# A change to a kernel

A Trainium2 kernel in raw Bass. Each change is traced through the code before it is run; then its result is given, and at the end why.

## The inputs

From the reference program:

~~~python
D_MODEL = 1024
BATCH = 1
SEQ = 1024
DEPTH = 1
GLA_HEADS = 4
GLA_KEY_DIM = D_MODEL // 2
GLA_VALUE_DIM = D_MODEL
GLA_HEAD_K = GLA_KEY_DIM // GLA_HEADS
GLA_HEAD_V = GLA_VALUE_DIM // GLA_HEADS
GATE_RANK = 16
GATE_NORMALIZER = 16.0
CHUNK = 64
POOL_GROUPS = 4
POOL_WIDTH = D_MODEL // 2
POOL_GROUP_W = POOL_WIDTH // POOL_GROUPS
POOL_OUT_GROUP_W = D_MODEL // POOL_GROUPS
POOL_WINDOWS = (2, 4, 8, 16)
N_BRANCHES = 2
D_FF = -(-8 * D_MODEL // (3 * 256)) * 256
IN_WIDTH = 2 * GLA_KEY_DIM + 2 * GLA_VALUE_DIM + 2 * GATE_RANK + POOL_WIDTH + N_BRANCHES * D_MODEL
EPS = 1e-6
ML_HEADS = 4
ML_QK = 64
ML_V = 128
ML_CONV = 4
ML_CHUNK = 64
MLA_HEADS = 8
MLA_NOPE = 64
MLA_ROPE = 32
MLA_V = 64
MLA_Q_RANK = 256
MLA_KV_RANK = 128
ROPE_THETA = 10000.0
Q_BLOCK = 128
D_FF_2 = 4 * D_MODEL
ML_WIDTH = ML_HEADS * ML_V
MLA_WIDTH = MLA_HEADS * MLA_V
MIX_WIDTH = ML_WIDTH + MLA_WIDTH
QK_COLS = 2 * ML_HEADS * ML_QK
GATE_COLS = 2 * ML_HEADS
_drawn_inputs = setup_inputs
def setup_inputs(seed=0):
    out = dict(first_inputs(seed))
    for name, value in second_inputs(seed + 1).items():
        if name != "x":
            out[name + "_2"] = value
    return out
def setup_inputs(seed=0):
    import zlib
    import numpy as np
    out = dict(_drawn_inputs(seed))
    spreads = {}
    factors = {'b_decay_fwd': 3.6,
     'b_decay_bwd': 3.493,
     'conv_b_2': 23.009,
     'q_norm_2': 6.955,
     'kv_norm_2': 4.3,
     'ml_head_norm_2': 8.0}
    for name, (base, spread) in spreads.items():
        noise = np.random.default_rng([zlib.crc32(name.encode()), seed]).standard_normal(out[name].shape)
        drawn = base * np.exp(spread * noise) if base else spread * noise
        out[name] = jnp.asarray(drawn.astype(out[name].dtype))
    for name, factor in factors.items():
        out[name] = (out[name] * factor).astype(out[name].dtype)
    return out
~~~

## The kernel

This version passes the check below. Parts that the changes do not touch are left out, as marked.

~~~python
import itertools
from contextlib import ExitStack
import concourse.bass as bass
from concourse import mybir
ALU = mybir.AluOpType
ACT = mybir.ActivationFunctionType
AX = mybir.AxisListType
F32 = mybir.dt.float32
F32R = mybir.dt.float32r
I32 = mybir.dt.int32
BF16 = mybir.dt.bfloat16
P = 128
# ... lines 13 to 53 left out
N_INP = len(IN_PAIRS)
IN_LAST = N_INP - 1
IN_ORDER = (0, 1, 2, 3, 4, 5, 6)
IN_FIRST = (0, 4, 3, 1, 2, 5, 6)
IN_SEQ = [(p, r) for r in IN_FIRST for p in range(2)] + [(p, r) for p in range(2, N_INP) for r in IN_ORDER]
IN_AT = {pr: m for m, pr in enumerate(IN_SEQ)}
N_IN_SEQ = len(IN_SEQ)
# ... lines 61 to 153 left out
SEMS = ("in_sum in_hi in_lo in_product in_first in_post t_fresh t_gained "
# ... lines 155 to 169 left out
LATER = {"sw_sum": ("z_log", 24), "sw_hi": ("e_ready", 32), "sw_lo": ("state_step", 56),
# ... lines 171 to 178 left out
         "latent_hi": ("in_hi", N_IN_SEQ),
         "latent_lo": ("in_lo", N_IN_SEQ),
         "q_copied": ("in_first", N_INP),
         "q_a": ("in_sum", 4 * N_INP),
         "mixm_hi": ("in_product", N_IN_SEQ),
# ... lines 184 to 197 left out
def two_block_kernel(nc, A, out):
# ... lines 199 to 224 left out
    with ctx:
# ... lines 226 to 350 left out
        def load_unit(sp, u, src, nk=KT, parts=None):
# ... lines 352 to 403 left out
        def mm_unit(pe, u, xhi, xlo, nk=KT, wait_k=None, pair=None, to=None, ks=None, w=None, begin=True, end=True,
# ... lines 405 to 411 left out
            ks = ks or tuple(range(nk))
# ... lines 413 to 505 left out
        def store_dve(dve, u, first, before, pair=None):
# ... lines 507 to 516 left out
        B2 = tuple(n + (N_IN - 1) // 2 for n in BEFORE_MIDS)
        ALL_IN = tuple(16 * n for n in B2)
# ... lines 519 to 555 left out
                pe.wait_ge(S["x_loaded"][h], 16)
                for k in range(KT):
                    n = h * KT + k
                    if n >= 4:
                        pe.wait_ge(S["xt_ev"], n - 3)
                    bank = PS[n % 4 // 2][:, n % 2 * HALF:n % 2 * HALF + HALF]
                    for c in range(4):
                        tr = pe.transpose(bank[:, c * P:(c + 1) * P],
                                          xin[:, 4 * h + c, k * P:(k + 1) * P], ident[:, :])
                    tr.then_inc(S["xt_tr"], 1)
        def start_act(act):
            for h in range(2):
                if h == 1:
                    act.wait_ge(S["vec_t"], 1)
                    act.activation(cols[:, :], PS[2][:, 0:NVEC], ACT.Copy).then_inc(S["cols_ready"], 1)
                for k in range(KT):
                    n = h * KT + k
                    act.wait_ge(S["xt_tr"], n + 1)
                    act.activation(acc[:, k, h * HALF:(h + 1) * HALF],
                                   PS[n % 4 // 2][:, n % 2 * HALF:n % 2 * HALF + HALF], ACT.Copy)\
                       .then_inc(S["xt_ev"], 1)
            act.wait_ge(S["xt_ev"], 2 * KT)
            act.dma_start(tile_of(x_d, 0, KT), acc[:, :, :]).then_inc(S["x_spilled"], 16)
            act.wait_ge(S["cols_ready"], 1)
        LR0 = 3072
        REST0 = LR0 + 32
        def part(t, i, j):
            return t[:, 4 * i:4 * i + 4, j * HALF:(j + 1) * HALF]
        T_OF = {3: 0, 1: 1, 2: 2, 5: 3}
        thi, tlo = ophi[:4], oplo[:4]
        t1, t2, t3, t4 = fresh[0], fresh[3], fresh[2], fresh[3]
        def piece(k, j):
            return acc[:, k, j * HALF:(j + 1) * HALF]
        in_firsts = [piece(0, 1), piece(4, 1)]
        in_u2 = [piece(0, 0), piece(5, 0)]
        in_u3 = piece(4, 0)
        in_sums = [(piece(2, 1), piece(3, 1), piece(5, 1)), (piece(1, 1), piece(6, 1), piece(7, 1))]
        in_out = [dict(zip(IN_OUTS, (piece(2, 0), piece(3, 0), piece(1, 0), piece(1, 1)))),
                  dict(zip(IN_OUTS, (piece(6, 0), piece(7, 0), piece(7, 1), piece(6, 1))))]
        in_raw = [raw[:, :, :].rearrange("p i (k c) -> p i k c", k=KT),
                  stage[:, :, :].rearrange("p i (k c) -> p i k c", k=KT)]
        def in_bank(p, r):
            return PS[2 * (p % 2) + (r in (1, 2, 5))][:, (r in (2, 5, 3, 6)) * HALF:(r in (2, 5, 3, 6)) * HALF + HALF]
        def in_ring(t, m):
            return t[:, 1 - m % 4 // 2, m % 2 * HALF:m % 2 * HALF + HALF]
        def in_landed(p):
            return S["w_landed"][p % 2], 32 * (p // 2 + 1) + (0 if p % 2 else LANDED[U_IN])
        def in_blocks(p):
            t = in_raw[p % 2]
            return [t[:, i, k:k + 4, :].rearrange("p k c -> p (k c)") for i in (0, 1) for k in (0, 4)]
        def in_sums_of(p):
            return in_sums[p if p < 2 else 0]
        def in_block(p, r):
            a11, a12, a21, a22 = in_blocks(p)
            s1, s2, s3 = in_sums_of(p)
            return (a11, s2, s3, s1, a12, a22, s2)[r]
        def in_pair_load(sp, p):
            if p == 0:
                sp.wait_ge(S["w_split"], 1)
            if p >= 2:
                sp.wait_ge(S["in_lo"], IN_AT[p - 2, 6] + 1)
            for i, c in enumerate(IN_PAIRS[p]):
                sp.dma_start(in_raw[p % 2][:, i, :, :], w_in[:, :, c * P:(c + 1) * P]).then_inc(S["w_landed"][p % 2], 16)
        def in_store(sp, p, what):
            sp.wait_ge(S["in_post"], IN_POST[p, what if what == "11" else what + "s"])
            i, j = int(what[0]) - 1, int(what[1]) - 1
            c = IN_PAIRS[p][i]
            sp.dma_start(proj[c * P:(c + 1) * P, j * HALF:(j + 1) * HALF], in_out[p % 2][what])\
              .then_inc(S["stored"][p % 2], 16)
        def in_sp(sp):
            load_unit(sp, Step(U_IN), w_in[:, :, LR0:LR0 + P])
            in_pair_load(sp, 1)
            in_pair_load(sp, 0)
            for p in range(N_INP):
                if p + 2 < N_INP:
                    in_pair_load(sp, p + 2)
                in_store(sp, p, "22")
                if p == IN_LAST:
                    sp.wait_ge(S["in_lo"], N_IN_SEQ)
                    sp.dma_start(gv, tile_of(proj, 8, 2)).then_inc(S["v_loaded"], 16)
                in_store(sp, p, "11")
                if p == IN_LAST - 1:
                    sp.wait_ge(S["in_lo"], IN_AT[p, 6] + 1)
                    for u in (MID0, MID0 + 1):
                        mid_weights(sp, u)
                in_store(sp, p, "21")
                in_store(sp, p, "12")
                if p == IN_LAST - 1:
                    sp.wait_ge(S["stored"][0], IN_STORED)
                    sp.dma_start(gq, proj[0:P, :]).then_inc(S["qk_loaded"], 16)
                    sp.dma_start(gk, proj[4 * P:5 * P, :]).then_inc(S["qk_loaded"], 16)
        def in_sum(pool, p, which):
            a11, a12, a21, a22 = in_blocks(p)
            s1, s2, s3 = in_sums_of(p)
            if which == 1:
                pool.wait_ge(*in_landed(p))
                if p >= 2:
                    pool.wait_ge(S["in_lo"], IN_AT[p - 1 if p > 2 else 0, 3] + 1)
                pool.tensor_tensor(s1, a21, a22, ALU.add).then_inc(S["in_sum"], 1)
            elif which == 2:
                pool.wait_ge(S["in_sum"], IN_SUM[p, 1])
                if p == 1:
                    pool.wait_ge(S["t_fresh"], 2)
                if p >= 2:
                    pool.wait_ge(S["in_lo"], IN_AT[p - 1 if p > 2 else 0, 6] + 1)
                pool.tensor_tensor(s2, s1, a11, ALU.subtract).then_inc(S["in_sum"], 1)
            elif which == 3:
                if p == 0:
                    pool.wait_ge(S["t_fresh"], 2)
                if p >= 2:
                    pool.wait_ge(S["in_lo"], IN_AT[p - 1 if p > 2 else 0, 2] + 1)
                pool.tensor_tensor(s3, a21, a11, ALU.subtract).then_inc(S["in_sum"], 1)
            else:
                pool.wait_ge(S["in_sum"], IN_SUM[p, 2])
                pool.wait_ge(S["in_lo"], IN_AT[p, 1] + 1)
                pool.tensor_tensor(s2, a12, s2, ALU.subtract).then_inc(S["in_sum"], 1)
        def in_hi(act, m):
            p, r = IN_SEQ[m]
            act.wait_ge(*in_landed(p))
            if r in IN_SUM_OF:
                act.wait_ge(S["in_sum"], IN_SUM[p, IN_SUM_OF[r]])
            if m >= 4:
                act.wait_ge(S["in_product"], m - 3)
# ... lines 679 to 685 stand in the diff
                eng.wait_ge(S["in_lo"], m)
            eng.tensor_tensor(in_ring(wlo, m), in_block(*IN_SEQ[m]), in_ring(whi, m).bitcast(F32), ALU.subtract)\
# ... lines 688 to 694 stand in the diff
            for which in (1, 2, 3, 4):
# ... lines 696 to 703 stand in the diff
                pe.wait_ge(S["in_post"], IN_POST[p - 2, "12"])
            if r == 4:
                pe.wait_ge(S["in_first"], p + 1)
            if r == 5:
                pe.wait_ge(S["in_post"], IN_POST[p, "u3"])
            if r == 6:
                pe.wait_ge(S["in_post"], IN_POST[p, "22"])
            if (p, r) == (0, 1):
                pe.wait_ge(S["rstd_ready"], NORM_AT["mix"] + 1)
            if (p, r) == (1, 1):
                pe.wait_ge(S["unit_out"][0], 1)
            pe.wait_ge(S["in_lo"], m + 1)
            if r in T_OF:
                pe.wait_ge(S["lo_ready"], KT + T_OF[r] + 1)
                hi, lo = thi[T_OF[r]], tlo[T_OF[r]]
            else:
                pe.wait_ge(S["lo_ready"], KT)
                hi, lo = [part(t, *{0: (0, 0), 4: (1, 0), 6: (1, 1)}[r]) for t in (h1hi, h1lo)]
            out = in_bank(p, r)
            opens = r in ((0, 1, 2, 3))
            for k in range(4):
                wh, wl = in_ring(whi, m)[:, k * P:(k + 1) * P], in_ring(wlo, m)[:, k * P:(k + 1) * P]
                for i, (w, x) in enumerate(((wh, hi), (wh, lo), (wl, hi))):
                    mm = pe.matmul(out, w, x[:, k, :], start=(opens and k == 0 and i == 0), stop=(k == 3 and i == 2),
                                   skip_group_check=not opens)
            mm.then_inc(S["in_product"], 1)
        def in_pe(pe):
            mm_unit(pe, Step(U_IN), h1hi, h1lo, to=PS[3], wait_k=lo_wait(pe, "mix"))
            norm_sum(pe, "mix", KT, ps=1)
            for m in range(N_IN_SEQ):
                if m == 3:
                    norm_spread(pe, "mix", ps=1)
                in_product(pe, m)
        def in_first(act, p):
            act.wait_ge(S["in_product"], IN_AT[p, 0] + 1)
            if p < 2:
                act.wait_ge(S["t_fresh"], p + 1)
                act.wait_ge(S["x_spilled"], 16)
            else:
                act.wait_ge(S["in_post"], IN_POST[p - 2, "u2"])
            act.activation(in_firsts[p % 2], in_bank(p, 0), ACT.Copy).then_inc(S["in_first"], 1)
        def t_hi(act, i):
            if i == 0:
                act.wait_ge(S["t_gained"], 1)
            else:
                act.wait_ge(S["t_fresh"], i + 1)
            act.activation(thi[i][:, :, :], (t1, t2, t3, t4)[i][:, :, :], ACT.Copy).then_inc(S["hi_ready"], 1)
        def t1_gained(act):
            act.wait_ge(S["t_fresh"], 1)
            for k in range(4):
                ins = act.activation(t1[:, k, :], t1[:, k, :], ACT.Copy, scale=col("norm_mix", k))
            ins.then_inc(S["t_gained"], 1)
        def in_act(act):
            for m in range(4):
                in_hi(act, m)
            in_first(act, 0)
            t1_gained(act)
            in_first(act, 1)
            t_hi(act, 0)
            in_hi(act, 4)
            in_hi(act, 5)
            norm_root(act, "mix", rstd[:, :], ps=1)
            t_hi(act, 1)
            in_hi(act, 6)
            in_hi(act, 7)
            t_hi(act, 2)
            in_hi(act, 8)
            in_hi(act, 9)
            t_hi(act, 3)
            for m in range(6, N_IN_SEQ):
                p, r = IN_SEQ[m]
                if r == 0:
                    in_first(act, p)
                if m + 4 < N_IN_SEQ:
                    in_hi(act, m + 4)
        def t1_dve(dve):
            dve.tensor_tensor(t1[:, :, :], part(acc, 0, 1), part(acc, 0, 0), ALU.subtract).then_inc(S["t_fresh"], 1)
        def t2_dve(dve):
            dve.wait_ge(S["t_gained"], 1)
            for k in range(4):
                ins = dve.scalar_tensor_tensor(out=t2[:, k, :], in0=part(acc, 1, 1)[:, k, :],
                                               scalar=col("norm_mix", 4 + k), in1=t1[:, k, :],
                                               op0=ALU.mult, op1=ALU.subtract)
            ins.then_inc(S["t_fresh"], 1)
        def t34_dve(dve, i):
            if i == 0:
                dve.wait_ge(S["t_fresh"], 2)
            else:
                dve.wait_ge(S["lo_ready"], KT + 2)
                dve.wait_ge(S["t_fresh"], 3)
            for k in range(4):
                ins = dve.scalar_tensor_tensor(out=(t3, t4)[i][:, k, :], in0=part(acc, i, 0)[:, k, :],
                                               scalar=col("norm_mix", 4 * i + k), in1=t2[:, k, :],
                                               op0=ALU.mult, op1=ALU.subtract)
            ins.then_inc(S["t_fresh"], 1)
        def t_lo(dve, i):
            dve.wait_ge(S["hi_ready"], KT + i + 1)
            dve.wait_ge(S["t_fresh"], max(2, i + 1))
            dve.tensor_tensor(tlo[i][:, :, :], (t1, t2, t3, t4)[i][:, :, :], thi[i][:, :, :].bitcast(F32),
                              ALU.subtract).then_inc(S["lo_ready"], 1)
        def lr_dve(dve):
            dve.wait_ge(S["unit_done"], U_IN + 1)
            dve.wait_ge(S["rstd_ready"], NORM_AT["mix"] + 1)
            dve.tensor_tensor(lrT, PS[3][0:32, :], rstd[0:32, :], ALU.mult).then_inc(S["unit_out"][0], 1)
        def in_post(dve, p, what):
            r = {"u2": 1, "u3": 2, "22": 3, "11": 4, "21": 5, "12": 6}.get(what)
            if r is None:
                t, j = in_out[p % 2][what[:2]], int(what[1]) - 1
                dve.wait_ge(S["in_post"], IN_POST[p, what[:2]])
                ins = dve.tensor_tensor(t, t, rstd[:, j * HALF:(j + 1) * HALF], ALU.mult)
            else:
                dve.wait_ge(S["in_product"], IN_AT[p, r] + 1)
                if what in IN_OUTS and p >= 2:
                    dve.wait_ge(S["stored"][p % 2], 64 * (p // 2))
                if what == "u2":
                    dve.wait_ge(S["in_first"], p + 1)
                    ins = dve.tensor_tensor(in_u2[p % 2], in_bank(p, 1), in_firsts[p % 2], ALU.add)
                elif what == "11":
                    ins = dve.tensor_tensor(in_out[p % 2]["11"], in_bank(p, 4), rstd[:, 0:HALF], ALU.mult)
                else:
                    dve.wait_ge(S["in_post"], IN_POST[p, "u3" if what == "22" else "u2"])
                    out = in_u3 if what == "u3" else in_out[p % 2][what]
                    ins = dve.tensor_tensor(out, in_bank(p, r), in_u3 if what == "22" else in_u2[p % 2], ALU.add)
            ins.then_inc(S["in_post"], 1)
        def in_dve(dve):
            in_lo(dve, 0)
            in_lo(dve, 1)
            t1_dve(dve)
            norm_mean(dve, "mix", KT, ps=1)
            t2_dve(dve)
            t_lo(dve, 0)
            in_lo(dve, 4)
            t34_dve(dve, 0)
            in_lo(dve, 5)
            t_lo(dve, 1)
            lr_dve(dve)
            in_lo(dve, 6)
            in_lo(dve, 7)
            t_lo(dve, 2)
            in_lo(dve, 8)
            t34_dve(dve, 1)
            in_lo(dve, 9)
            t_lo(dve, 3)
# ... lines 847 to 853 stand in the diff
        MID, END = (63, 64), (P - 1, 0)
        Ering = [lt[:, :], mn[:, :]]
        MID0 = 1
        MID_ROW = 24
        MIDS = (N_IN - MID0) // GH
        def order(d):
            return list(range(C)) if d == 0 else list(range(C - 1, -1, -1))
        def mid_bank(i):
            return 1 if i == 1 else 0
        def mid_weights(sp, u):
            c0 = REST0 + (u - MID0) * P
            if u < N_IN:
                load_unit(sp, Step(u), w_in[:, :, c0:c0 + P])
            else:
                ya_wo_unit(sp, u - N_IN)
        def gla_sp(sp):
            def qkv(h):
                sp.wait_ge(S["qk_weighted"], 8 * h)
                sp.dma_start(gq, proj[h * P:(h + 1) * P, :]).then_inc(S["qk_loaded"], 16)
                sp.dma_start(gk, proj[(4 + h) * P:(5 + h) * P, :]).then_inc(S["qk_loaded"], 16)
                sp.wait_ge(S["vt_ready"], 2 * h)
                sp.dma_start(gv, tile_of(proj, 8 + 2 * h, 2)).then_inc(S["v_loaded"], 16)
            def gate(h):
                if h:
                    sp.wait_ge(S["o_gate"], 4 * h)
                sp.dma_start(gr, tile_of(proj, 16 + 2 * h, 2)).then_inc(S["r_loaded"], 16)
            for i in range(2):
                sp.wait_ge(S["stored"][i], IN_STORED)
            gate(0)
            for h in range(GH):
                for i in range(MIDS):
                    u = Step(MID0 + MIDS * h + i)
                    if h == GH - 1 and i == MIDS - 1:
                        sp.wait_ge(S["o_lo"], 1)
                        sp.dma_start(ub, proj[25 * P:26 * P, :]).then_inc(S["u_loaded"], 16)
                    sp.wait_ge(S["unit_out"][u.par], u.nth())
                    sp.dma_start(proj[(MID_ROW + u.c) * P:(MID_ROW + u.c + 1) * P, :], stage[:, u.par, :])\
                      .then_inc(S["stored"][u.par], 16)
                    mid_weights(sp, u.c + 2)
                    if i == 2 and h < GH - 1:
                        qkv(h + 1)
                    if i == 2 and h == GH - 1:
                        sp.wait_ge(S["qk_weighted"], 8 * GH)
                        sp.wait_ge(S["vt_ready"], 2 * GH)
                        sp.wait_ge(S["o_stored"], 32 * (GH - 1))
                        for k in range(6):
                            sp.dma_start(oback[k], o_d[k * P:(k + 1) * P, :]).then_inc(S["o_back"][k // 5], 16)
                if h < GH - 1:
                    gate(h + 1)
        def mid_pool(pool):
            for u in range(MID0, N_IN):
                if u < MID0 + 2:
                    pool.wait_ge(S["in_product"], N_IN_SEQ - 2 if u == MID0 else N_IN_SEQ)
                split_unit(pool, Step(u))
        def wup_pool(pool):
            pool.memset(wup[:, :, :], 0.0).then_inc(S["wup_zero"], 1)
        def wup_sp(sp):
            sp.wait_ge(S["wup_zero"], 1)
            sp.dma_start(wup[0:16, 0, :], A["w_decay_up_fwd"][0]).then_inc(S["gla_loaded"], 16)
            sp.dma_start(wup[16:32, 1, :], A["w_decay_up_bwd"][0]).then_inc(S["gla_loaded"], 16)
        def gla_pe(pe):
            pe.wait_ge(S["gla_loaded"], 32)
            pe.wait_ge(S["unit_out"][0], 1)
            pe.wait_ge(S["in_post"], IN_POST[IN_LAST, "21"])
            def z(h, d):
                if d == 0 and h:
                    pe.wait_ge(S["state_step"], 14 * h)
                if d == 1:
                    pe.wait_ge(S["sc_fwd"], h + 1)
                for b in range(2):
                    mm = pe.matmul(PS[3 - 2 * d][:, b * HALF:(b + 1) * HALF], wup[:, d, h * P:(h + 1) * P],
                                   lrT[:, b * HALF:(b + 1) * HALF], start=True, stop=True)
                mm.then_inc(S["z_ready"], 1)
            def turn_v(h):
                pe.wait_ge(S["v_loaded"], 16 * (h + 1))
                pe.wait_ge(S["in_post"], IN_POST[IN_LAST, "12"])
                if h:
                    pe.wait_ge(S["o_gate"], 4 * h - 1)
                for half in range(2):
                    if half:
# ... lines 934 to 1103 left out
        def gla_dve(dve):
            dve.wait_ge(S["x_spilled"], 16)
            dve.wait_ge(S["in_post"], IN_POST[IN_LAST, "12s"])
# ... lines 1107 to 1112 left out
            dve.wait_ge(S["in_lo"], N_IN_SEQ)
# ... lines 1114 to 1578 left out
        def silu_act(act, i, which):
            if which == 1:
                act.wait_ge(*count("s_post", posted(2 * i, "11")))
            else:
                act.wait_ge(*count("h_floor", 3 * i + (1, None, 2, 3)[which]))
            b = hidden(i, (6, 0, 4, 3)[which])
            act.activation(b, b, ACT.Silu).then_inc(S["h_square"], 1)
        def f1_act(act):
# ... lines 1587 to 1614 left out
            for which in range(4):
                silu_act(act, 0, which)
                weight_hi(act, 13 + which)
# ... lines 1618 to 1641 left out
        def gate_again(dve, i, which):
            n, t = ((6, H2), (0, H1), (4, H1), (3, H2))[which]
            dve.wait_ge(*count("h_square", 4 * i + which + 1))
# ... lines 1645 to 1671 left out
        def f1_dve(dve):
# ... lines 1673 to 1699 left out
            for which, what in enumerate(OUTS_OF_PAIR[2:]):
                gate_again(dve, 0, which)
# ... lines 1702 to 2906 left out
        def weight_sums(pool, p, which):
# ... lines 2908 to 2910 left out
            if which == 1:
# ... lines 2912 to 2917 left out
            elif which == 2:
# ... lines 2919 to 2965 left out
        def pair_sums(pool, p):
            for which in (1, 2):
                weight_sums(pool, p, which)
# ... lines 2969 to 3223 left out
        def square_act(act, p, which):
            q = p - P2
            if which == 1:
                act.wait_ge(*count("s_post", posted(p, "11")))
            else:
                act.wait_ge(*count2("h_floor", 3 * q + (1, None, 2, 3)[which]))
            b = hidden(q, (6, 0, 4, 3)[which])
# ... lines 3231 to 3645 left out
~~~

## The check

Each version is built for the chip and then run in the instruction-level simulator with its race detector on. The run must end, and the outputs must be finite and agree with the reference within bounds. A version can fail by a data race, a semaphore race, a deadlock, NaN or inf, wrong values, a read of memory that it has not written, or a refusal by the build. The simulator fills memory that was never written with NaN and refuses most reads of bytes that still belong to an earlier tile. The race detector takes semaphore waits and drains, with what follows from them, as order. Queue order serves between TensorE's matmuls and transposes, except in the row-tile case below; on another engine it does not order a compute instruction's write after an earlier compute instruction's read, whatever the distance. It also counts as data races, when nothing orders them, two engines on one PSUM bank and 32-partition quadrant, reads included; two matmuls from different row tiles of one tiling mode into one bank and quadrant; and two Pool instructions in which different Q7 cores both read or both write the same 16 partitions, the cores being counted from each operand's start partition. A wait on an engine's compute instruction covers its earlier compute instructions. Most reads of SBUF or PSUM bytes last written under another tensor's name are refused, padding included.

## Change 1, to the kernel above

~~~diff
--- before.py
+++ after.py
@@ -679,7 +679,7 @@
             elif m >= 2:
                 act.wait_ge(S["unit_done"], U_IN + 1)
             act.activation(in_ring(whi, m), in_block(p, r), ACT.Copy).then_inc(S["in_hi"], 1)
-        POOL_LOW = (2, 3)
+        POOL_LOW = (2, 3) + tuple(range(14, N_IN_SEQ))
         def in_lo(eng, m):
             eng.wait_ge(S["in_hi"], m + 1)
             if m and (m in POOL_LOW) != (m - 1 in POOL_LOW):
@@ -688,7 +688,7 @@
                .then_inc(S["in_lo"], 1)
         def in_pool(pool):
             split_unit(pool, Step(U_IN))
-            for m in POOL_LOW:
+            for m in POOL_LOW[:2]:
                 in_lo(pool, m)
             pool.wait_ge(S["x_spilled"], 16)
             pool.wait_ge(S["t_fresh"], 1)
@@ -696,8 +696,12 @@
                 for p in range(2):
                     in_sum(pool, p, which)
             for p in range(2, N_INP):
-                for which in (1, 3, 2, 4):
+                for which in (1, 3, 2):
                     in_sum(pool, p, which)
+                for r in IN_ORDER:
+                    in_lo(pool, IN_AT[p, r])
+                    if r == 1:
+                        in_sum(pool, p, 4)
         def in_product(pe, m):
             p, r = IN_SEQ[m]
             if r == 0 and p >= 2:
@@ -847,7 +851,7 @@
             for m in range(6, N_IN_SEQ):
                 for what in in_posts(*IN_SEQ[m]):
                     in_post(dve, IN_SEQ[m][0], what)
-                if m + 4 < N_IN_SEQ:
+                if m + 4 < N_IN_SEQ and m + 4 not in POOL_LOW:
                     in_lo(dve, m + 4)
         NORM16 = 1.0 / 16.0
         QSCALE = float(P) ** -0.5
~~~

### Trace

1. Hunks in order.
 - `POOL_LOW` gains `range(14, N_IN_SEQ)`, which selects the engine that runs `in_lo` and the handover wait on `in_lo`.
 - `in_pool` runs only `POOL_LOW[:2]`, m = 2 and 3, at its head.
 - For p >= 2, Pool issues sums 1, 3, 2, then seven `in_lo`, with sum 4 after r = 1. This touches `raw`/`stage`, `in_sums[0]`, `whi`, `wlo`, `in_sum` and `in_lo`.
 - `in_dve` skips `in_lo` for m+4 in `POOL_LOW`.

2. Is each m issued exactly once? `IN_SEQ` puts p = 0, 1 at m = 0..13 and p >= 2 at 7p + r. DVE names 0, 1 and 4..9 explicitly, then its loop gives 10..13 (m = 6..9). Pool gives 2, 3, then 14..20 for p = 2, and 7p..7p+6 up to `N_IN_SEQ - 1`. The printed row layout suggests 12 pairs and 84 products. Every m occurs once, in ascending order per engine, so the final count is unchanged.

3. Can two engines' increments of `in_lo` meet one wait? `(m in POOL_LOW) != (m - 1 in POOL_LOW)` holds at m = 2, 4 and 14, and `eng.wait_ge(S["in_lo"], m)` follows. At 14, Pool waits for 14, so all DVE increments have landed. No DVE increment follows in this phase, so no semaphore race arises at the boundary.

4. Does the ring stay safe? `in_lo(14)` writes slot 2 of `wlo`, last read by product 10. It waits `in_hi` >= 15, and `in_hi(14)` waited `in_product` >= 11. Product 10 in turn waited `in_lo` >= 11, which also orders the older write. For m = 18 and 83 the same chain gives products 14 and 79. ACT's rewrite of `whi` slot m waits product m-4, which waited `in_lo(m-4)`, the Pool reader. The chain closes without queue order.

5. Do Pool's reads see Pool's own sums? The race detector takes semaphore waits and drains, with what follows from them, as order, and Pool has no drain here, so semaphores must serve. `in_lo(15)` (r = 1) reads s2 after `in_hi` >= 16, and `in_hi(15)` waited `in_sum` for sum 2. Sum 4 rewrites s2 after `pool.wait_ge(S["in_lo"], IN_AT[p, 1] + 1)`, here 16, which Pool's just-issued `in_lo(15)` meets. r = 6 waits for ACT, which waited for sum 4. Sum order remains 1, 3, 2, 4, so the `IN_SUM` counts still match.

6. Next pair: p = 3 rewrites s1 after `in_lo` >= 18, s2 after 21, s3 after 17. These cover the Pool reads at m = 17, 20 and 16. s1 was also read by sum 2 of p = 2, which sum 4's wait on `IN_SUM[p, 2]` covered. For p = 2 the thresholds are 5, 13 and 9, all among p = 0's values and met without Pool's new work. The last pair repeats p = 3's pattern.

7. Could Pool lock? Before m = 14 it needs pair 2; SP's load waits `in_lo` >= 13, produced by DVE and Pool's early two. Sum 4 of p = 0, 1 waits 7 and 8, from DVE. DVE's m = 13 needs sums already issued. For p = 3, `in_hi(22)` needs sum 2, which Pool issues after `in_lo(20)`; ACT issued `in_hi(20)` two trips earlier. Product 20 needs `in_lo(20)`, besides posts and sums of p = 2. Load 4 waits 21, after Pool has completed pair 2 and before its sums for p = 4. `in_first(2)` waits product 14, whose `in_hi` was issued at trip 10. No cycle appears.

8. Does a load overwrite `raw` or `stage` early? `in_pair_load` waits `in_lo` for (p-2, 6); Pool's increment covers its earlier reads, and `in_hi` covers ACT's.

9. What relied on DVE issuing the lows? `gla_dve` waits `"12s"`, whose post waited the last product, hence the last `in_lo`; it then waits `in_lo` explicitly. SP's `gv` and mid loads wait `in_lo` too. `mid_pool` waits `N_IN_SEQ - 2` for MID0 (index 1, products 80 and 81) and `N_IN_SEQ` for the other; each covers Pool's reads of `whi`. The code placing `split_unit`'s output is left out.

10. Operand legality: the low subtraction reads and writes SBUF on all partitions, and the same call ran on Pool for m = 2, 3. No PSUM operand is added, and core partitions coincide. The arithmetic is unchanged.

11. No fault was found. The riskiest access is sum 4's in-place write of s2 right behind Pool's read, closed by its `in_lo` wait; the handover at m = 14 is closed by the wait for 14. The forecast is a pass, with residual doubt for left-out code.

Verdict before the run: it passes the check (chance of passing: 90 in 100).

### Result

The version failed with a semaphore race.

~~~text
SemaphoreRace: SP (I-330) increments semaphore 241:w_landed1 from 192 to 208 and is not ordered after Activation (I-3391)'s wait for it >= 192, which can be met by SP (I-315) (incremented it to 176), SP (I-316) (incremented it to 192) and also by SP (I-316) (incremented it to 192) and this update: on hardware the wait may pass after either.
~~~

## Trying a fix

The message's 192 is `in_landed(11)`, 32 * (11 // 2 + 1): Activation's I-3391 waits for the last odd pair, whose two DMAs are SP's I-315 and I-316. I-330 raises w_landed1 to 208; it is likely unit `MID0`'s load. SP waits there only for `in_lo` >= 77, which ends pair 10. Formerly SP's "11" store of pair 10 also waited for DVE's post of product 74, queued behind DVE's `in_lo(77)`; that waited for `in_hi(77)`, hence for pair 11's landing. The `not in POOL_LOW` skip in `in_dve` removes this link. A repair must order the load after the counted increments. SP's own `in_landed(IN_LAST)` wait does that for ACT's and Pool's waits alike. Unit 2's semaphore stays covered: `in_lo` >= 77 follows pair 10's landing.

~~~diff
--- before.py
+++ after.py
@@ -637,4 +637,5 @@
                 if p == IN_LAST - 1:
                     sp.wait_ge(S["in_lo"], IN_AT[p, 6] + 1)
+                    sp.wait_ge(*in_landed(IN_LAST))
                     for u in (MID0, MID0 + 1):
                         mid_weights(sp, u)
~~~

The added wait counts I-315 and I-316, so every later increment of w_landed1 is ordered after them, which makes ACT's and Pool's waits for 192 safe. SP issued pair 11's load one trip earlier, and that load depends on nothing SP does later, so no deadlock arises. No count changes. The remaining risk is another order that left-out code took from DVE's lows; the printed reuses have waits of their own. Chance of passing: 88 in 100.

The patched version passed the check.

The pass confirms that the added wait orders the later load after pair 11's landing; the patched version was not run on a chip. It cures the fault and keeps all the lows that the change moved to Pool. It gives up issuing the first two mid loads before pair 11 lands, an overlap that the original kernel did not have either. The printed code shows no second place to mend. The word "must" in the try is too strict: ordering the load after every wait for 192 would also have served. The bodies of `load_unit` and `in_posts` are left out, so two points are inferred: that I-330 is the load of unit `MID0`, and that the post of product 74 stood right behind `in_lo(77)`. The message and the passing run agree with both.

## Why change 1 failed

For a wait for at least a count, an increment that the wait did not count is safe when it is ordered after the wait, or after the increments that the wait counted. Before the change, DVE's queue of lows and posts ordered the load after ACT's wait in `in_hi(77)`, and through that wait after the counted increments, which served the other waits for 192. The added SP wait supplies the second order directly.

The Trainium skill's DMA page says that two DMAs in flight on one semaphore can let a wait pass before the earlier one's data has landed. A chip could therefore have read stale weights.

The trace in hindsight. Step 9 went wrong in what it rested on "SP's `gv` and mid loads wait `in_lo` too". The sentence is true, but the step took any `in_lo` wait to be enough. It did not put the count 77 beside pair 11's products, m = 77 to 83, or ask which semaphore the mid loads increment. It listed explicit waits that survive, while the order lost was implicit. Step 11 carried the omission into its forecast of a pass, and named sum 4's write of s2 as the riskiest access.

Step 3 asked about semaphore races only for `in_lo`, at the handovers, and step 8 checked only whether pair loads overwrite buffers. Neither visited `w_landed`.

The printed code showed that the order was lost; which semaphore the mid loads increment stands in `load_unit`, which is left out. `in_landed` gives pair 11 the odd semaphore, and Pool's wait for it comes after `in_lo(76)`. After the change `in_store(sp, p, "11")` proves only product 74, which needs lows up to m = 74. None of these needs `in_hi(77)`. The thresholds in step 6 recount correctly.

To carry over. When instructions move off an engine, check what later increments of that engine had implied through them, here the landing of the previous DMAs on a semaphore that another load is about to increment.
